# PSUM tag assignment for the FFN norm statistic and the alternating gate/up accumulators

A Trainium2 kernel in Tile, reviewed for correctness before it was run.

## The reference

~~~python
import math
import jax
import jax.numpy as jnp
from jax import lax
import numpy as np
D_MODEL = 2048
BATCH = 1
SEQ = 256
DEPTH = 2
HEAD_DIM = 128
N_GROUPS = 4
HEADS_PER_GROUP = D_MODEL // (N_GROUPS * HEAD_DIM)
GROUP_WIDTH = HEADS_PER_GROUP * HEAD_DIM
DIFF_QK_DIM = HEAD_DIM // 2
Q_BLOCK = 128
MOBA_BLOCK = 256
MOBA_TOPK = 3
MOBA_Q_CHUNK = 32
ROPE_THETA = 10000.0
NORM_EPS = 1e-6
DIFF_SUBLN_EPS = 1e-5
FFN_HIDDEN = -(-8 * D_MODEL // (3 * 256)) * 256
SPLIT_SIZES = (GROUP_WIDTH, GROUP_WIDTH, GROUP_WIDTH, HEADS_PER_GROUP,
               GROUP_WIDTH, GROUP_WIDTH, GROUP_WIDTH,
               GROUP_WIDTH, GROUP_WIDTH, GROUP_WIDTH,
               GROUP_WIDTH, GROUP_WIDTH, GROUP_WIDTH)
IN_COLS = sum(SPLIT_SIZES)
kernel_name = 'hybrid_parallel_heads_fox_moba_diff_stickbreak'
def _rmsnorm(x, g, eps=NORM_EPS):
    xf = x.astype(jnp.float32)
    y = xf * lax.rsqrt(jnp.mean(xf * xf, axis=-1, keepdims=True) + eps)
    return (y * g.astype(jnp.float32)).astype(x.dtype)
def _rope_tables(s_len, dim):
    inv = 1.0 / (ROPE_THETA ** (jnp.arange(0, dim, 2, dtype=jnp.float32) / dim))
    ang = jnp.arange(s_len, dtype=jnp.float32)[:, None] * inv[None, :]
    return jnp.cos(ang), jnp.sin(ang)
def _apply_rope(x, cos, sin):
    x1, x2 = jnp.split(x.astype(jnp.float32), 2, axis=-1)
    out = jnp.concatenate([x1 * cos - x2 * sin, x2 * cos + x1 * sin], axis=-1)
    return out.astype(x.dtype)
def _heads(a):
    b, s, w = a.shape
    return a.reshape(b, s, w // HEAD_DIM, HEAD_DIM).transpose(0, 2, 1, 3)
def _merge(a):
    b, h, s, d = a.shape
    return a.transpose(0, 2, 1, 3).reshape(b, s, h * d)
def _to_blocks(a, blk):
    b, h, s, d = a.shape
    return a.reshape(b, h, s // blk, blk, d).transpose(2, 0, 1, 3, 4)
def _from_blocks(o):
    n, b, h, blk, d = o.shape
    return o.transpose(1, 2, 0, 3, 4).reshape(b, h, n * blk, d)
def _split_cols(z):
    points = [int(p) for p in np.cumsum(SPLIT_SIZES)[:-1]]
    return jnp.split(z, points, axis=-1)
def _forgetting_attention(q, k, v, f_logit):
    s_len, d = q.shape[2], q.shape[3]
    nq = s_len // Q_BLOCK
    c = jnp.cumsum(jax.nn.log_sigmoid(f_logit.astype(jnp.float32)), axis=-1)
    kpos = jnp.arange(s_len)
    scale = d ** -0.5
    def one_block(args):
        qb, cb, q0 = args
        qpos = q0 + jnp.arange(Q_BLOCK)
        logits = jnp.einsum('bhqd,bhkd->bhqk', qb, k).astype(jnp.float32) * scale
        logits = logits + cb[..., :, None] - c[..., None, :]
        logits = jnp.where(kpos[None, :] <= qpos[:, None], logits, -jnp.inf)
        p = jax.nn.softmax(logits, axis=-1)
        return jnp.einsum('bhqk,bhkd->bhqd', p.astype(v.dtype), v)
    c_blocks = c.reshape(c.shape[0], c.shape[1], nq, Q_BLOCK).transpose(2, 0, 1, 3)
    out = lax.map(one_block, (_to_blocks(q, Q_BLOCK), c_blocks, jnp.arange(nq) * Q_BLOCK))
    return _from_blocks(out)
def _moba_attention(q, k, v):
    b, h, s_len, d = q.shape
    n_kb = -(-s_len // MOBA_BLOCK)
    pad = n_kb * MOBA_BLOCK - s_len
    kb = jnp.pad(k, ((0, 0), (0, 0), (0, pad), (0, 0))).reshape(b, h, n_kb, MOBA_BLOCK, d)
    vb = jnp.pad(v, ((0, 0), (0, 0), (0, pad), (0, 0))).reshape(b, h, n_kb, MOBA_BLOCK, d)
    k_mean = jnp.mean(kb.astype(jnp.float32), axis=3)
    top_k = min(MOBA_TOPK, n_kb)
    n_sel = top_k + 1
    blk_ids = jnp.arange(n_kb)
    offs = jnp.arange(MOBA_BLOCK)
    bi = jnp.arange(b)[:, None, None, None]
    hi = jnp.arange(h)[None, :, None, None]
    scale = d ** -0.5
    def one_chunk(args):
        qc, q0 = args
        qpos = q0 + jnp.arange(MOBA_Q_CHUNK)
        own = qpos // MOBA_BLOCK
        own_b = jnp.broadcast_to(own[None, None, :, None], (b, h, MOBA_Q_CHUNK, 1))
        gate = jnp.einsum('bhqd,bhnd->bhqn', qc.astype(jnp.float32), k_mean)
        gate = jnp.where(blk_ids[None, :] < own[:, None], gate, -jnp.inf)
        _, top = lax.top_k(gate, top_k)
        sel = jnp.concatenate([top, own_b], axis=-1)
        slot_ok = jnp.concatenate([top < own_b, jnp.ones_like(own_b, dtype=bool)], axis=-1)
        k_sel = kb[bi, hi, sel]
        v_sel = vb[bi, hi, sel]
        logits = jnp.einsum('bhqd,bhqnkd->bhqnk', qc, k_sel).astype(jnp.float32) * scale
        kpos = sel[..., None] * MOBA_BLOCK + offs
        mask = slot_ok[..., None] & (kpos <= qpos[None, None, :, None, None])
        logits = jnp.where(mask, logits, -jnp.inf).reshape(b, h, MOBA_Q_CHUNK, n_sel * MOBA_BLOCK)
        p = jax.nn.softmax(logits, axis=-1).reshape(b, h, MOBA_Q_CHUNK, n_sel, MOBA_BLOCK)
        return jnp.einsum('bhqnk,bhqnkd->bhqd', p.astype(v_sel.dtype), v_sel)
    nq = s_len // MOBA_Q_CHUNK
    out = lax.map(one_chunk, (_to_blocks(q, MOBA_Q_CHUNK), jnp.arange(nq) * MOBA_Q_CHUNK))
    return _from_blocks(out)
def _differential_attention(q, k, v, lam, lam_init, g_sub, cos, sin):
    s_len = q.shape[2]
    nq = s_len // Q_BLOCK
    q1 = _apply_rope(q[..., :DIFF_QK_DIM], cos, sin)
    q2 = _apply_rope(q[..., DIFF_QK_DIM:], cos, sin)
    k1 = _apply_rope(k[..., :DIFF_QK_DIM], cos, sin)
    k2 = _apply_rope(k[..., DIFF_QK_DIM:], cos, sin)
    kpos = jnp.arange(s_len)
    scale = DIFF_QK_DIM ** -0.5
    def one_block(args):
        q1b, q2b, q0 = args
        qpos = q0 + jnp.arange(Q_BLOCK)
        causal = kpos[None, :] <= qpos[:, None]
        l1 = jnp.einsum('bhqd,bhkd->bhqk', q1b, k1).astype(jnp.float32) * scale
        l2 = jnp.einsum('bhqd,bhkd->bhqk', q2b, k2).astype(jnp.float32) * scale
        p1 = jax.nn.softmax(jnp.where(causal, l1, -jnp.inf), axis=-1)
        p2 = jax.nn.softmax(jnp.where(causal, l2, -jnp.inf), axis=-1)
        p = p1 - lam * p2
        return jnp.einsum('bhqk,bhkd->bhqd', p.astype(v.dtype), v)
    out = lax.map(one_block, (_to_blocks(q1, Q_BLOCK), _to_blocks(q2, Q_BLOCK), jnp.arange(nq) * Q_BLOCK))
    out = _from_blocks(out)
    return _rmsnorm(out, g_sub, DIFF_SUBLN_EPS) * (1.0 - lam_init)
def _stick_breaking_attention(q, k, v):
    s_len, d = q.shape[2], q.shape[3]
    nq = s_len // Q_BLOCK
    kpos = jnp.arange(s_len)
    scale = d ** -0.5
    def one_block(args):
        qb, q0 = args
        qpos = q0 + jnp.arange(Q_BLOCK)
        z = jnp.einsum('bhqd,bhkd->bhqk', qb, k).astype(jnp.float32) * scale
        strict = kpos[None, :] < qpos[:, None]
        log_beta = jax.nn.log_sigmoid(z)
        log_1m = jnp.where(strict, jax.nn.log_sigmoid(-z), 0.0)
        between = lax.cumsum(log_1m, axis=3, reverse=True) - log_1m
        a = jnp.where(strict, jnp.exp(log_beta + between), 0.0)
        return jnp.einsum('bhqk,bhkd->bhqd', a.astype(v.dtype), v)
    out = lax.map(one_block, (_to_blocks(q, Q_BLOCK), jnp.arange(nq) * Q_BLOCK))
    return _from_blocks(out)
def setup_inputs(seed: int = 0) -> dict:
    key = jax.random.key(seed)
    ks = jax.random.split(key, 16)
    f32 = jnp.float32
    def nrm(k, shape, scale):
        return jax.random.normal(k, shape, f32) * scale
    return {
        'x': nrm(ks[0], (BATCH, SEQ, D_MODEL), 1.0),
        'w_in': nrm(ks[1], (DEPTH, D_MODEL, IN_COLS), D_MODEL ** -0.5),
        'b_fgate': nrm(ks[2], (DEPTH, HEADS_PER_GROUP), 0.1),
        'w_out': nrm(ks[3], (DEPTH, D_MODEL, D_MODEL), D_MODEL ** -0.5),
        'diff_lq1': nrm(ks[4], (DEPTH, DIFF_QK_DIM), 0.1),
        'diff_lk1': nrm(ks[5], (DEPTH, DIFF_QK_DIM), 0.1),
        'diff_lq2': nrm(ks[6], (DEPTH, DIFF_QK_DIM), 0.1),
        'diff_lk2': nrm(ks[7], (DEPTH, DIFF_QK_DIM), 0.1),
        'diff_subln': 1.0 + nrm(ks[8], (DEPTH, HEAD_DIM), 0.02),
        'attn_norm': 1.0 + nrm(ks[9], (DEPTH, D_MODEL), 0.02),
        'w_gate': nrm(ks[10], (DEPTH, D_MODEL, FFN_HIDDEN), D_MODEL ** -0.5),
        'w_up': nrm(ks[11], (DEPTH, D_MODEL, FFN_HIDDEN), D_MODEL ** -0.5),
        'w_down': nrm(ks[12], (DEPTH, FFN_HIDDEN, D_MODEL), FFN_HIDDEN ** -0.5),
        'ffn_norm': 1.0 + nrm(ks[13], (DEPTH, D_MODEL), 0.02),
        'final_norm': 1.0 + nrm(ks[14], (D_MODEL,), 0.02),
    }
def reference(x, w_in, b_fgate, w_out, diff_lq1, diff_lk1, diff_lq2, diff_lk2, diff_subln,
              attn_norm, w_gate, w_up, w_down, ffn_norm, final_norm):
    s_len = x.shape[1]
    cos_full, sin_full = _rope_tables(s_len, HEAD_DIM)
    cos_half, sin_half = _rope_tables(s_len, DIFF_QK_DIM)
    for l in range(DEPTH):
        h = _rmsnorm(x, attn_norm[l])
        z = jnp.einsum('bsd,dc->bsc', h, w_in[l])
        (fq, fk, fv, fg, mq, mk, mv, dq, dk, dv, sq, sk, sv) = _split_cols(z)
        fox = _forgetting_attention(_heads(fq), _heads(fk), _heads(fv),
                                    (fg + b_fgate[l]).transpose(0, 2, 1))
        moba = _moba_attention(_apply_rope(_heads(mq), cos_full, sin_full),
                               _apply_rope(_heads(mk), cos_full, sin_full), _heads(mv))
        lam_init = 0.8 - 0.6 * math.exp(-0.3 * l)
        lam = (jnp.exp(jnp.sum(diff_lq1[l].astype(jnp.float32) * diff_lk1[l].astype(jnp.float32)))
               - jnp.exp(jnp.sum(diff_lq2[l].astype(jnp.float32) * diff_lk2[l].astype(jnp.float32)))
               + lam_init)
        diff = _differential_attention(_heads(dq), _heads(dk), _heads(dv), lam, lam_init,
                                       diff_subln[l], cos_half, sin_half)
        sb = _stick_breaking_attention(_heads(sq), _heads(sk), _heads(sv))
        mixed = jnp.concatenate([_merge(fox), _merge(moba), _merge(diff), _merge(sb)], axis=-1)
        x = x + jnp.einsum('bsc,cd->bsd', mixed, w_out[l])
        h = _rmsnorm(x, ffn_norm[l])
        act = jax.nn.silu(jnp.einsum('bsd,df->bsf', h, w_gate[l])) * jnp.einsum('bsd,df->bsf', h, w_up[l])
        x = x + jnp.einsum('bsf,fd->bsd', act, w_down[l])
    return _rmsnorm(x, final_norm)
_drawn_inputs = setup_inputs
def setup_inputs(seed=0):
    import zlib
    import numpy as np
    out = dict(_drawn_inputs(seed))
    spreads = {}
    factors = {'b_fgate': 4.133, 'diff_subln': 5.739, 'ffn_norm': 3.142, 'final_norm': 2.795}
    for name, (base, spread) in spreads.items():
        noise = np.random.default_rng([zlib.crc32(name.encode()), seed]).standard_normal(out[name].shape)
        drawn = base * np.exp(spread * noise) if base else spread * noise
        out[name] = jnp.asarray(drawn.astype(out[name].dtype))
    for name, factor in factors.items():
        out[name] = (out[name] * factor).astype(out[name].dtype)
    return out
~~~

## The kernel before

This version passed the check below.

Parts that the change does not touch are left out, as marked.

~~~python
import math
from collections import deque
from contextlib import ExitStack
import numpy as np
import concourse.bass as bass
import concourse.tile as tile
from concourse import mybir
from concourse._compat import with_exitstack
F32 = mybir.dt.float32
F32R = mybir.dt.float32r
BF16 = mybir.dt.bfloat16
AF = mybir.ActivationFunctionType
ALU = mybir.AluOpType
AX = mybir.AxisListType.X
PSUM = bass.MemoryType.PSUM
P = 128
D = 2048
S = 256
DEPTH = 2
WARM = 9
NH = 4
HD = 128
GW = NH * HD
NJ = D // P
FFN = 5632
NF = FFN // P
GC = 512
NFC = FFN // GC
EPS = 1e-6
SUB_EPS = 1e-5
NEG = -3.0e38
ORDER = ("diff", "moba", "fox", "sb")
# ... lines 33 to 47 left out
C_COS = {"moba": 0, "diff": 512}
C_ID = 1024
C_ONE = C_ID + P
C_U = C_ONE + P
C_SL = C_U + P
C_KEEP = C_SL + P
C_TRI = C_KEEP
C_NU = C_TRI + P
C_NONE = C_NU + P
C_MQ = C_NONE + P
C_MK = C_MQ + P
C_ALL = C_MK + P
def constants():
    c = np.zeros((P, C_ALL), np.float32)
    pos = np.arange(S, dtype=np.float32)
    for name, dim in (("moba", HD), ("diff", HD // 2)):
# ... lines 64 to 66 left out
        c[:, C_COS[name]:C_COS[name] + S] = np.tile(np.cos(ang).T, (r, 1))
        c[:, C_COS[name] + S:C_COS[name] + 2 * S] = np.tile(np.sin(ang).T, (r, 1))
# ... lines 69 to 77 left out
V_GA, V_GF, V_WF, V_SUB, V_B, V_LAM = 0, 16, 32, 96, 97, 104
V_LAYER = V_LAM + 4 * 64
V_FIN = DEPTH * V_LAYER
V_ALL = V_FIN + 16
# ... lines 82 to 113 left out
                order = np.concatenate([HEAD0[g] * P + np.arange(GW) for g in ORDER])
                put(inp["w_out"][l], order[what[2] * 256:what[2] * 256 + 256], np.arange(what[1] * GC, what[1] * GC + GC), GC)
            elif kind == "ffn":
                c = slice(what[1] * GC, what[1] * GC + GC)
                for n, name in enumerate(("w_gate", "w_up")):
                    blocks[at:at + NJ, :, n * GC:n * GC + GC] = inp[name][l][:, c][pd].reshape(NJ, P, GC)
                at += NJ
            elif kind == "down":
                put(inp["w_down"][l], pf, slice(what[1] * GC, what[1] * GC + GC), GC)
            else:
                put(inp["w_down"][l], pf, pd[what[1] * 256:what[1] * 256 + 256], 256)
    vec[:, V_FIN:V_FIN + 16] = inp["final_norm"][pd].reshape(16, P).T
    return {"x_t": x_t, "vec": vec, "w": blocks, "consts": constants()}
OUT_ORDER = [(0, kb) for kb in range(6)] + [(1, 0), (1, 1), (0, 6), (0, 7)] + [(1, kb) for kb in range(2, 8)]
OUT_ORDER += [(c, kb) for c in range(2, 4) for kb in range(8)]
def plan():
    out = []
    for l in range(DEPTH):
        for g in ORDER:
            pairs = [("pair", (l, g, which, hp), 4) for which in ("q", "k") for hp in range(2)]
            v = [("v", (l, g), 8)]
            out += v + pairs if g == ORDER[0] else pairs + v
        out += [("out", (l, c, kb), 1) for c, kb in OUT_ORDER]
        out += [("ffn", (l, c), NJ) for c in range(NFC)]
        out += [("down", (l, c), NFC * 2) for c in range(3)]
        out += [("last", (l, c), NFC) for c in (6, 7)]
    return out
@with_exitstack
def trunk(ctx: ExitStack, tc: tile.TileContext, x_t, vec, w, consts, y_t):
    nc = tc.nc
    V, A, G, T = nc.vector, nc.scalar, nc.gpsimd, nc.tensor
    cp = ctx.enter_context(tc.tile_pool(name="cp", bufs=1))
    big = ctx.enter_context(tc.tile_pool(name="big", bufs=1))
    wp = ctx.enter_context(tc.tile_pool(name="wp", bufs=3))
    tp = ctx.enter_context(tc.tile_pool(name="tp", bufs=2))
    ps = ctx.enter_context(tc.tile_pool(name="ps", bufs=4, space=PSUM))
    dr = ctx.enter_context(tc.tile_pool(name="dr", bufs=2, space=bass.MemoryType.DRAM))
    ctx.enter_context(tc.manual_schedule())
    n_blocks = sum(n for _, _, n in plan())
    raws, halves = {}, {}
    RAW, SPLIT = 4, 3
    def load(b):
        raws[b] = wp.tile([P, 1024], F32, name=f"raw{b}", tag="raw", bufs=RAW)
        nc.sync.dma_start(raws[b], w[b])
    def split_parts(b, parts=1):
        raw = raws.pop(b)
        hi = wp.tile([P, 1024], F32R, name=f"hi{b}", tag="hi", bufs=SPLIT)
        lo = wp.tile([P, 1024], F32R, name=f"lo{b}", tag="lo", bufs=SPLIT)
        n = 1024 // parts
        for i in range(parts):
            c = slice(i * n, i * n + n)
            A.activation(hi[:, c], raw[:, c], AF.Copy)
            V.tensor_tensor(lo[:, c], raw[:, c], hi[:, c].bitcast(F32), op=ALU.subtract)
            yield
        halves[b] = (hi, lo)
    def split(b):
        for _ in split_parts(b):
            pass
    vecs = cp.tile([P, V_ALL], F32, name="vecs")
    x_all = big.tile([P, NJ, S], F32, name="x_all")
    xs = [x_all[:, j] for j in range(NJ)]
    con = cp.tile([P, C_KEEP], F32, name="con")
    con_in = big.tile([P, C_ALL - C_KEEP], F32, name="con_in", tag="t13")
    nc.scalar.dma_start(vecs[:, :V_GF], vec[:, :V_GF])
    beside = {b: [(x_all[:, 2 * b:2 * b + 2], x_t[:, 2 * b:2 * b + 2])] for b in range(1, NJ // 2)}
    for b, (to, of, c0, c1) in enumerate([(con, consts, C_ID, C_KEEP), (con, consts, 512, C_ID), (con, consts, 0, 512),
                                          (vecs, vec, V_GF, V_ALL)]):
        beside[NJ // 2 + b] = [(to[:, c0:c1], of[:, c0:c1])]
    beside[NJ // 2 + 4] = [(con_in, consts[:, C_KEEP:])]
    raws[0] = wp.tile([P, 1024], F32, name="raw0", tag="raw", bufs=RAW)
    for j in range(2):
        nc.sync.dma_start(xs[j], x_t[:, j])
        nc.sync.dma_start(raws[0][:, j * 512:j * 512 + 512], w[0][:, j * 512:j * 512 + 512])
    loaded, done_split = 1, 0
    def run_ahead(b):
        nonlocal loaded, done_split
        while done_split < min(b + SPLIT, n_blocks):
            while loaded < min(done_split + RAW, n_blocks):
                for to, of in beside.get(loaded, ()):
                    nc.sync.dma_start(to, of)
                load(loaded)
                loaded += 1
            if done_split < NJ // 2:
                parts = split_parts(done_split, 1 if done_split else 2)
                for j in range(2 * done_split, 2 * done_split + 2):
                    halves_of_x(j, vcol(0, V_GA + j))
                    next(parts, None)
                for _ in parts:
                    pass
            else:
                split(done_split)
            done_split += 1
    def cst(at, n=P):
        return con[:, at:at + n]
    ident = cst(C_ID)
    id_bf = cp.tile([P, P], BF16, name="id_bf")
    mq_bf = cp.tile([P, P], BF16, name="mq_bf")
    mk_bf = cp.tile([P, P], BF16, name="mk_bf")
    con_r = cp.tile([P, 4, P], F32R, name="con_r")
    tri_r, nu_r, none_r, one_r = (con_r[:, n] for n in range(4))
    def vcol(l, at, n=1):
        return vecs[:, l * V_LAYER + at:l * V_LAYER + at + n]
    evacs, background, spare = deque(), deque(), deque()
    def step(queue):
        if queue:
            try:
                next(queue[0])
            except StopIteration:
                queue.popleft()
                return step(queue)
    def tick():
        step(evacs)
        step(background)
        step(spare)
    def finish(steps):
        while True:
            try:
                next(steps)
            except StopIteration as e:
                return e.value
    def drain(queue):
        while queue:
            step(queue)
    xh = {}
    state = {}
    def new_norm():
        state["acc"] = tp.tile([P, S], F32, name="acc", tag="acc", bufs=1)
    def square_sum(j):
        if j == 0:
            A.activation(state["acc"], xs[0], AF.Square)
        else:
            sq = tp.tile([P, S], F32, name="sq", tag="sq")
            A.activation(sq, xs[j], AF.Square)
            G.tensor_tensor(state["acc"], state["acc"], sq, op=ALU.add)
    def halves_of_x(j, gain, E=V):
        xh[j] = big.tile([P, 2 * S], F32R, name=f"xh{j}", tag=f"xh{j}")
        A.activation(xh[j][:, :S], xs[j], AF.Copy, scale=gain)
        E.scalar_tensor_tensor(xh[j][:, S:], xs[j], gain, xh[j][:, :S].bitcast(F32), op0=ALU.mult, op1=ALU.subtract)
    def inv_sqrt(out, v, n):
        t = tp.tile([P, 2, 8], F32, name="isq", tag="isq")
        A.activation(t[:, 0, :n], v, AF.Ln)
        A.activation(t[:, 0, :n], t[:, 0, :n], AF.Exp, scale=-0.5)
        V.tensor_tensor(t[:, 1, :n], t[:, 0, :n], t[:, 0, :n], op=ALU.mult)
        V.tensor_tensor(t[:, 1, :n], t[:, 1, :n], v, op=ALU.mult)
        V.tensor_scalar(t[:, 1, :n], t[:, 1, :n], -0.5, 1.5, op0=ALU.mult, op1=ALU.add)
        V.tensor_tensor(out, t[:, 0, :n], t[:, 1, :n], op=ALU.mult)
    def diag_product(cols):
        diag = tp.tile([P, 2, P], F32, name="diag", tag="diag", bufs=1)
        for t in range(2):
            V.tensor_scalar(diag[:, t], ident, cols[:, t:t + 1], None, op0=ALU.mult)
        yield
        pbc = ps.tile([P, 512], F32, name="pbc", tag="at")
        for t in range(2):
            T.matmul(pbc[:, t * P:(t + 1) * P], cst(C_ONE), diag[:, t], start=t == 0, stop=t == 1)
        return pbc
    def norm_steps():
        acc = state["acc"]
        yield
        pst = ps.tile([P, 512], F32, name="pss", tag="at")
        for t in range(2):
            T.matmul(pst[:, t:t + 1], acc[:, t * P:(t + 1) * P], cst(C_ONE, 1), start=t == 0, stop=t == 1)
        yield
        v = tp.tile([P, 2], F32, name="v", tag="nv")
        V.tensor_scalar(v, pst[:, :2], 1.0 / D, EPS, op0=ALU.mult, op1=ALU.add)
        rcol = tp.tile([P, 2], F32, name="rcol", tag="rcol")
        inv_sqrt(rcol, v, 2)
        state["rcol"] = rcol
    def attn_norm_steps(l):
        yield from norm_steps()
        pbc = yield from diag_product(state["rcol"])
        rbc = tp.tile([P, S], F32, name="rbc", tag="rbc", bufs=1)
        A.activation(rbc, pbc[:, :S], AF.Copy)
        state["rbc"] = rbc
        rope = tp.tile([P, 4, S], F32, name="rope", tag="back", bufs=1)
        for n in range(4):
            V.tensor_tensor(rope[:, n], con[:, n * S:(n + 1) * S], rbc, op=ALU.mult)
        state["rope"] = {"moba": (rope[:, 0], rope[:, 1]), "diff": (rope[:, 2], rope[:, 3])}
    block = 0
    def pair_product(src):
        nonlocal block
        out = ps.tile([P, 2, S], F32, name="pp", tag="mm")
        for kb in range(4):
            run_ahead(block)
            hi, lo = halves.pop(block)
            for kk in range(4):
                k = kb * 4 + kk
                xk = src[k]
                for c in range(2):
                    at = kk * 256 + c * P
                    T.matmul(out[:, c], hi[:, at:at + P], xk[:, S:], start=k == 0 and c == 0, stop=False)
                    T.matmul(out[:, c], lo[:, at:at + P], xk[:, :S], start=False, stop=False)
                    T.matmul(out[:, c], hi[:, at:at + P], xk[:, :S], start=False, stop=k == NJ - 1 and c == 1)
            block += 1
            tick()
        return out
    def v_product():
        nonlocal block
        outs = [ps.tile([P, GW], F32, name=f"pv{t}", tag="mm") for t in range(2)]
        for kb in range(8):
            rows_block(x_source, outs, kb, 8)
        return outs
    def x_source(k):
        while k not in xh:
            step(evacs)
        return xh[k]
    def rows_block(source, outs, kb, n_b):
        nonlocal block
        run_ahead(block)
        hi, lo = halves.pop(block)
        for kk in range(2):
            wh, wl = hi[:, kk * GC:(kk + 1) * GC], lo[:, kk * GC:(kk + 1) * GC]
            xk = source(2 * kb + kk)
            first, last = kb == 0 and kk == 0, kb == n_b - 1 and kk == 1
            for t in range(2):
                xhi, xlo = xk[:, t * P:(t + 1) * P], xk[:, S + t * P:S + (t + 1) * P]
                T.matmul(outs[t], xlo, wh, start=first, stop=False)
                T.matmul(outs[t], xhi, wl, start=False, stop=False)
                T.matmul(outs[t], xhi, wh, start=False, stop=last)
        block += 1
        tick()
    def gate_up_product(tag):
        nonlocal block
        outs = [[ps.tile([P, GC], F32, name=f"{n}{t}", tag=tag) for t in range(2)] for n in ("gate", "up")]
        for k in range(NJ):
            run_ahead(block)
            hi, lo = halves.pop(block)
            xk = x_source(k)
            for t in range(2):
                xhi, xlo = xk[:, t * P:(t + 1) * P], xk[:, S + t * P:S + (t + 1) * P]
                for st, wt, first, last in ((xlo, hi, k == 0, False), (xhi, lo, False, False), (xhi, hi, False, k == NJ - 1)):
                    for n in range(2):
                        T.matmul(outs[n][t], st, wt[:, n * GC:(n + 1) * GC], start=first, stop=last)
            block += 1
            tick()
        return outs
    def turn_steps(get):
        tr = tp.tile([P, 2, GC], F32, name="tr", tag="tr", bufs=1)
        for t in range(2):
            V.transpose(tr[:, t], get(t))
        yield
        mem = dr.tile([2, 4, 32, 4, P], F32, name="mem", tag="mem")
        nc.sync.dma_start(mem.rearrange("t i r g n -> (i r) t (g n)"), tr)
        yield
        yield
        back = tp.tile([P, 8, 4, 32], F32, name="back", tag="back", bufs=1)
        for g in range(4):
            nc.sync.dma_start(back[32 * g:32 * g + 32].rearrange("r a k n -> r a (k n)"),
                              mem[:, :, :, g].rearrange("t i r n -> r (t i) n"))
        yield
        yield
        return back.rearrange("p a k n -> p k a n")
    def product(sources, n_b, tags=("mm",), order=None, split_halves=True, done=None):
        nonlocal block
        outs = [None] * len(tags)
        for n, kb in order or [(n, kb) for kb in range(n_b) for n in range(len(tags))]:
            if kb == 0:
                outs[n] = [ps.tile([P, 2 * S], F32, name=f"po{c}", tag=tags[n]) for c in range(2)]
            run_ahead(block)
            hi, lo = halves.pop(block)
            for kk in range(4):
                k = kb * 4 + kk
                xk = sources(k)
                for c in range(2):
                    at = kk * 256 + c * P
                    end = k == 4 * n_b - 1
                    if split_halves:
                        T.matmul(outs[n][c], hi[:, at:at + P], xk, start=k == 0, stop=False)
                        T.matmul(outs[n][c][:, S:], lo[:, at:at + P], xk[:, :S], start=False, stop=end)
                    else:
                        o = outs[n][c][:, :S]
                        T.matmul(o, hi[:, at:at + P], xk[:, S:], start=k == 0, stop=False)
                        T.matmul(o, lo[:, at:at + P], xk[:, :S], start=False, stop=False)
                        T.matmul(o, hi[:, at:at + P], xk[:, :S], start=False, stop=end)
            block += 1
            if done and kb == n_b - 1:
                done(n, outs[n])
            tick()
        return outs
    heads = {}
    def tmp(n, shape, name, dtype=F32):
        return big.tile(shape, dtype, name=name, tag=f"t{n}")
    def rope_pair(name, out, hp, pp):
        cos, sin = state["rope"][name]
        both = tp.tile([P, 2, 2, S], F32, name="mcs", tag="tr", bufs=1)
        mc, ms = both[:, 0], both[:, 1]
        V.tensor_tensor(mc, pp, cos[:, None, :].to_broadcast([P, 2, S]), op=ALU.mult)
        V.tensor_tensor(ms, pp, sin[:, None, :].to_broadcast([P, 2, S]), op=ALU.mult)
        n = 64 if name == "moba" else 32
        yield
        for i in range(P // n):
            if i * n == 64:
                yield
            r = slice(i * n, (i + 1) * n)
            h = 2 * hp + i * n // 64
            to = 0 if name == "moba" else 64 * (i % 2)
            V.tensor_tensor(out[to:to + n, h], mc[r, 0], ms[r, 1], op=ALU.subtract)
            V.tensor_tensor(out[to + n:to + 2 * n, h], mc[r, 1], ms[r, 0], op=ALU.add)
    def plain_pair(out, hp, pp, scale):
        rbc = state["rbc"][:, None, :].to_broadcast([P, 2, S])
        if scale is None:
            V.tensor_tensor(out[:, 2 * hp:2 * hp + 2], pp, rbc, op=ALU.mult)
        else:
            V.scalar_tensor_tensor(out[:, 2 * hp:2 * hp + 2], pp, scale, rbc, op0=ALU.mult, op1=ALU.mult)
        yield
    def softmax_steps(scores, scale, p0, p1, rs, pair_scale=None):
        s0, s1 = scores
        mx = tp.tile([P, 8], F32, name="mx", tag="mx")
        n = 4 // len(s0)
        for i, s in enumerate(s0):
            V.tensor_reduce(mx[:, n * i:n * i + n], s, axis=AX, op=ALU.max, negate=True)
        for i in range(2):
            V.tensor_reduce(mx[:, 4 + 2 * i:6 + 2 * i], s1[i], axis=AX, op=ALU.max, negate=True)
        if scale != 1.0:
            V.tensor_scalar(mx, mx, scale, None, op0=ALU.mult)
        yield
        sums = tp.tile([P, 8], F32, name="sums", tag="sums")
# ... lines 430 to 437 left out
    def transpose_steps(p0, p1, units, t0, t1):
        a = ps.tile([P, 2, S], F32, name="pta", tag="at")
        b = ps.tile([P, 2, P], F32, name="ptb", tag="at")
# ... lines 441 to 448 left out
    def new_mixed(name, hp):
        i = HEAD0[name] // 2 + hp
        return big.tile([P, 2, 2 * S], F32R, name=f"mix{i}", tag=f"m{i}")
# ... lines 452 to 458 left out
    def pv_steps(name, t0, t1, ready):
        v = yield from wait_for(ready)
        outs = []
        for hp in range(2):
            o = ps.tile([P, 2, S], F32, name="po", tag="at")
            for i in range(2):
                h = 2 * hp + i
                T.matmul(o[:, i], v[:, 0, h * P:(h + 1) * P], t0[:, h], start=i == 0, stop=False)
                T.matmul(o[:, i, P:], v[:, 1, h * P:(h + 1) * P], t1[:, h], start=False, stop=i == 1)
            outs.append(o)
        yield
        for hp, o in enumerate(outs):
# ... lines 471 to 475 left out
    def gate_steps(l):
        for _ in range(22):
            yield
        acc = big.tile([P, NH, S], F32, name="gacc", tag="m6")
        wf = tp.tile([P, NJ, NH], F32, name="wf", tag="wf", bufs=1)
# ... lines 481 to 483 left out
        for j in range(NJ):
            for i in range(2):
# ... lines 486 to 489 left out
                else:
                    V.scalar_tensor_tensor(acc[:, h], xs[j], wf[:, j, h:h + 1], acc[:, h], op0=ALU.mult, op1=ALU.add)
                    t = tp.tile([P, S], F32, name="gt", tag="gt", bufs=1)
# ... lines 493 to 496 left out
    def gate_end_steps(l):
# ... lines 498 to 500 left out
        pf = ps.tile([P, 2, 256], F32, name="pf", tag="at")
# ... lines 502 to 506 left out
        f = tp.tile([P, 2, NH], F32, name="f", tag="f", bufs=1)
        e = tp.tile([P, 2, NH], F32, name="e", tag="e", bufs=1)
# ... lines 509 to 515 left out
        ls = tp.tile([P, 2, NH], F32, name="ls", tag="ls", bufs=1)
        V.scalar_tensor_tensor(ls, f, 0.0, e, op0=ALU.min, op1=ALU.subtract)
        hi = tp.tile([P, 2, NH], F32R, name="ls_hi", tag="ls_hi", bufs=1)
# ... lines 519 to 521 left out
    def fox_steps(l, q, k, ready):
# ... lines 523 to 532 left out
        s0 = ps.tile([P, NH, P], F32, name="s0", tag="at")
# ... lines 534 to 541 left out
        for n in range(2):
            s = ps.tile([P, 2, S], F32, name=f"s1{n}", tag="at")
# ... lines 544 to 549 left out
            for c in range(2):
                T.matmul(s[:, c, P:], id_bf, mq_bf, start=False, stop=c == 1)
            s1.append(s)
            yield
        rs = tp.tile([P, 8], F32, name="rs", tag="rs")
# ... lines 555 to 564 left out
    def moba_steps(l, q, k, ready):
# ... lines 566 to 568 left out
        rs = tp.tile([P, 8], F32, name="rs", tag="rs")
        yield from softmax_steps(scores, HD ** -0.5, p0, p1, rs)
        yield from finish_softmax("moba", p0, p1, rs, t0, t1, ready)
    def score_steps(units, banks):
        n = 4 // banks
        s0 = [ps.tile([P, n, P], F32, name=f"s0{i}", tag="at") for i in range(banks)]
# ... lines 575 to 582 left out
        s1 = [ps.tile([P, 2, S], F32, name=f"s1{i}", tag="at") for i in range(2)]
# ... lines 584 to 592 left out
    def diff_steps(l, q, k, ready):
        t0, t1 = tmp(10, [P, 4, S], "t0"), tmp(11, [P, 4, P], "t1")
        nlam = state["nlam", l]
        for hp in range(2):
# ... lines 597 to 599 left out
            rs = tp.tile([P, 8], F32, name="rs", tag="rs")
# ... lines 601 to 614 left out
        ss = tp.tile([P, 2, NH], F32, name="ss", tag="ss")
        po = []
        for t in range(2):
            o = ps.tile([P, NH, P], F32, name=f"on{t}", tag="at")
            for h in range(NH):
                vh = [v[:, c, h * P:(h + 1) * P] for c in range(2)]
                T.matmul(o[:, h], t0[:, h, t * P:(t + 1) * P], vh[0], start=h == 0, stop=t == 0 and h == NH - 1)
                if t:
                    T.matmul(o[:, h], t1[:, h], vh[1], start=False, stop=h == NH - 1)
            po.append(o)
        yield
        for t in range(2):
# ... lines 627 to 630 left out
        ro = tp.tile([P, 2, NH], F32, name="ro", tag="ro")
# ... lines 632 to 637 left out
        for hp in range(2):
            o = ps.tile([P, 2, S], F32, name="ot", tag="at")
# ... lines 640 to 648 left out
    def sb_steps(l, q, k, ready):
# ... lines 650 to 653 left out
        for i in range(2):
            z = ps.tile([P, 2, S], F32, name=f"z{i}", tag="at")
            for c in range(2):
                h = 2 * i + c
                T.matmul(z[:, c], k[:, h, :P], q[:, h], start=c == 0, stop=c == 1)
            z0.append(z)
        z1 = ps.tile([P, 4, P], F32, name="z1", tag="at")
        for h in range(NH):
# ... lines 662 to 701 left out
        A.activation(t1, z1, AF.Exp)
        yield
        yield from pv_steps("sb", t0, t1, ready)
    STEPS = {"fox": fox_steps, "moba": moba_steps, "diff": diff_steps, "sb": sb_steps}
    def setup_steps():
        while loaded < 16:
            yield
        V.tensor_copy(id_bf, ident)
        V.tensor_copy(mq_bf, con_in[:, C_MQ - C_KEEP:C_MQ - C_KEEP + P])
        V.tensor_copy(mk_bf, con_in[:, C_MK - C_KEEP:C_MK - C_KEEP + P])
        A.activation(con_r[:, :3], con_in[:, :3 * P].rearrange("p (n c) -> p n c", n=3), AF.Copy)
        A.activation(one_r, cst(C_ONE), AF.Copy)
        yield
        e = tp.tile([P, DEPTH, 2], F32, name="le", tag="le", bufs=1)
        for l in range(DEPTH):
            lv = vcol(l, V_LAM, 256).rearrange("p (a b d) -> p a b d", a=2, b=2)
            pr = tp.tile([P, 2, 64], F32, name="pr", tag="pr", bufs=1)
            V.tensor_tensor(pr, lv[:, :, 0], lv[:, :, 1], op=ALU.mult)
            V.tensor_reduce(e[:, l], pr, axis=AX, op=ALU.add)
        yield
        A.activation(e, e, AF.Exp)
        yield
        for l in range(DEPTH):
            init = 0.8 - 0.6 * math.exp(-0.3 * l)
            nl = cp.tile([P, 1], F32, name=f"nlam{l}")
            V.tensor_tensor(nl, e[:, l, 1:2], e[:, l, 0:1], op=ALU.subtract)
            V.tensor_scalar(nl, nl, -init, None, op0=ALU.add)
            state["nlam", l] = nl
            gs = cp.tile([P, 1], F32, name=f"gsub{l}")
            V.tensor_scalar(gs, vcol(l, V_SUB), 1.0 - init, None, op0=ALU.mult)
            state["gsub", l] = gs
        yield
    def first_squares():
        for j in range(NJ):
            square_sum(j)
            if j % 2:
                yield
    def attention(l):
        if l == 0:
            evacs.append(first_squares())
        evacs.append(attn_norm_steps(l))
        for n, name in enumerate(ORDER):
            at = 3 * (n % 2)
            qk = {"q": tmp(at, [P, NH, S], "q"), "k": tmp(at + 1, [P, NH, S], "k")}
            vt = tmp(at + 2, [P, 2, GW], "v")
            ready = {}
            def v_part():
                outs = v_product()
                if n:
                    drain(evacs)
                evacs.append(v_steps(vt, outs, ready))
                if n:
                    drain(evacs)
            def pairs():
                for which in ("q", "k"):
                    for hp in range(2):
                        pp = pair_product(xh)
                        if name in ("moba", "diff"):
                            evacs.append(rope_pair(name, qk[which], hp, pp))
                        else:
                            evacs.append(plain_pair(qk[which], hp, pp, HD ** -0.5 if which == "q" else None))
                evacs.append(mark(ready))
            if n == 0:
                if l == 0:
                    background.append(setup_steps())
                spare.append(gate_steps(l))
                v_part()
                pairs()
                background.append(group_steps(l, name, qk, ready))
            else:
                pairs()
                background.append(group_steps(l, name, qk, ready))
                v_part()
    def v_steps(vt, outs, ready):
        for t in range(2):
            A.activation(vt[:, t], outs[t], AF.Copy, scale=state["rcol"][:, t:t + 1])
        ready["v"] = vt
        yield
    def mark(ready):
        ready["qk"] = True
        yield
    def group_steps(l, name, qk, ready):
        while "qk" not in ready:
            yield
        yield from STEPS[name](l, qk["q"], qk["k"], ready)
    def add_to_x(c, po, gain):
        def use(j):
            if gain is not None:
                halves_of_x(j, gain(j))
            square_sum(j)
            if gain is None:
                A.activation(xs[j], xs[j], AF.Copy, scale=vecs[:, V_FIN + j:V_FIN + j + 1])
        for i in range(2):
            j = 2 * c + i
            t = tp.tile([P, S], F32, name="xt", tag="g")
            V.tensor_tensor(t, xs[j], po[i][:, S:], op=ALU.add)
            V.tensor_tensor(xs[j], t, po[i][:, :S], op=ALU.add)
            if i:
                use(j - 1)
            yield
        use(2 * c + 1)
        yield
    def add_turned(n, outs, gain):
        new = yield from turn_steps(lambda t: outs[t])
        of = x_all[:, 4 * n:4 * n + 4].rearrange("p k (a n) -> p k a n", n=32)
        V.tensor_tensor(of, of, new, op=ALU.add)
        for j in range(4 * n, 4 * n + 4):
            if gain is not None:
                halves_of_x(j, gain(j))
            square_sum(j)
            if gain is None:
                A.activation(xs[j], xs[j], AF.Copy, scale=vecs[:, V_FIN + j:V_FIN + j + 1])
            if j % 2:
                yield
    def out_projection(l):
        order = [HEAD0[g] + h for g in ORDER for h in range(NH)]
        new_norm()
        xh.clear()
        def source(k):
            if order[k] not in heads:
                drain(background)
            return heads[order[k]]
        outs = {}
        for n, kb in OUT_ORDER:
            if kb == 0:
                outs[n] = [ps.tile([P, GC], F32, name=f"po{t}", tag="mm") for t in range(2)]
            rows_block(source, outs[n], kb, 8)
            if kb == 7:
                evacs.append(add_turned(n, outs[n], lambda j: vcol(l, V_GF + j)))
        heads.clear()
    def ffn(l):
        act = {}
        def act_steps(c, gates, ups):
            mul = []
            for t in range(2):
                r = state["rcol"][:, t:t + 1]
                g = tp.tile([P, GC], F32, name="g", tag="g")
                A.activation(g, gates[t], AF.Silu, scale=r)
                V.scalar_tensor_tensor(g, ups[t], r, g, op0=ALU.mult, op1=ALU.mult)
                mul.append(g)
            yield
            new = yield from turn_steps(lambda t: mul[t])
            for i in range(2):
                n = 2 * c + i
                a = big.tile([P, 2, 2 * S], F32R, name=f"act{n}", tag=f"m{n}" if n < 8 else f"t{n - 8}")
                ah, al = (a[:, :, h * S:(h + 1) * S].rearrange("p k (a n) -> p k a n", n=32) for h in range(2))
                A.activation(ah, new[:, 2 * i:2 * i + 2], AF.Copy)
                V.tensor_tensor(al, new[:, 2 * i:2 * i + 2], ah.bitcast(F32), op=ALU.subtract)
                for k in range(2):
                    act[2 * n + k] = a[:, k]
                yield
        def source(k):
            while k not in act:
                step(evacs)
            return act[k]
        evacs.append(norm_steps())
        for c in range(NFC):
            evacs.append(act_steps(c, *gate_up_product(("mm", "at")[c % 2])))
        new_norm()
        xh.clear()
        last = l + 1 == DEPTH
        gain = None if last else lambda j: vcol(l + 1, V_GA + j)
        for n in range(3):
            outs = [ps.tile([P, GC], F32, name=f"po{t}", tag="mm") for t in range(2)]
            for kb in range(NF // 2):
                rows_block(source, outs, kb, NF // 2)
            evacs.append(add_turned(n, outs, gain))
        if last:
            A.activation(tp.tile([P, 1], F32, name="pre", tag="pre", bufs=1), cst(C_ONE, 1), AF.Sqrt)
        evacs.append(add_to_x(6, product(source, 11)[0], gain))
        if last:
            final_norm(product(source, 11, split_halves=False)[0])
        else:
            evacs.append(add_to_x(7, product(source, 11)[0], gain))
    def final_norm(po):
        drain(evacs)
        sums = ps.tile([P, 2], F32, name="sums_ps", tag="at")
        def add(sq, first, last):
            for t in range(2):
                T.matmul(sums[:, t:t + 1], sq[:, t * P:(t + 1) * P], cst(C_ONE, 1), start=first and t == 0,
                         stop=last and t == 1)
        add(state["acc"], True, False)
        for i in range(2):
            j = NJ - 2 + i
            V.tensor_tensor(xs[j], xs[j], po[i][:, :S], op=ALU.add)
            sq = tp.tile([P, S], F32, name="sq", tag="sq")
            A.activation(sq, xs[j], AF.Square)
            add(sq, False, i == 1)
        v = tp.tile([P, 2], F32, name="v", tag="nv")
        V.tensor_scalar(v, sums, 1.0 / D, EPS, op0=ALU.mult, op1=ALU.add)
        r = tp.tile([P, 2, 2], F32, name="rf", tag="rf", bufs=1)
        A.activation(r[:, 0], v, AF.Sqrt)
        for j in range(NJ - 2, NJ):
            A.activation(xs[j], xs[j], AF.Copy, scale=vecs[:, V_FIN + j:V_FIN + j + 1])
        V.reciprocal(r[:, 0], r[:, 0])
        V.tensor_tensor(r[:, 1], r[:, 0], r[:, 0], op=ALU.mult)
        V.scalar_tensor_tensor(r[:, 1], r[:, 1], -0.5, v, op0=ALU.mult, op1=ALU.mult)
        V.scalar_tensor_tensor(r[:, 0], r[:, 1], 1.5, r[:, 0], op0=ALU.add, op1=ALU.mult)
        pbc = finish(diag_product(r[:, 0]))
        rbc = tp.tile([P, S], F32, name="rbc", tag="rbc", bufs=1)
        A.activation(rbc, pbc[:, :S], AF.Copy)
        at = 0
        for n in (1, 1, 2, 2, 2, 2, 1, 1):
            for j in range(at, at + n):
                V.tensor_tensor(xs[j], xs[j], pbc[:, :S], op=ALU.mult)
            nc.sync.dma_start(y_t[:, at:at + n], x_all[:, at:at + n])
            at += n
        for j in range(at, NJ, 2):
            for i in range(2):
                G.tensor_tensor(xs[j + i], xs[j + i], rbc, op=ALU.mult)
            nc.scalar.dma_start(y_t[:, j:j + 2], x_all[:, j:j + 2])
    zero = tp.tile([P, 2 * S], BF16, name="zero", tag="g")
    pre = tp.tile([P, 1], F32, name="pre", tag="pre", bufs=1)
    G.memset(pre, 0.0)
    A.activation(pre, pre, AF.Copy)
    V.memset(zero, 0.0)
    pz = ps.tile([P, 2 * S], F32, name="pz", tag="at")
    for n in range(WARM):
        T.matmul(pz, zero[:, :P], zero, start=n == 0, stop=n == WARM - 1)
    new_norm()
    for l in range(DEPTH):
        attention(l)
        out_projection(l)
        ffn(l)
def kernel(**inputs):
    import concourse.bacc as bacc
    from concourse.bass_utils import run_bass_kernel_spmd
    nc = bacc.Bacc("TRN2", target_bir_lowering=False, num_devices=1)
    arrays = lay_out({k: np.asarray(v) for k, v in inputs.items()})
    args = [nc.dram_tensor(n, a.shape, F32, kind="ExternalInput").ap() for n, a in arrays.items()]
    y = nc.dram_tensor("y_t", (P, NJ, S), F32, kind="ExternalOutput").ap()
    with tile.TileContext(nc) as tc:
        trunk(tc, *args, y)
    r = run_bass_kernel_spmd(nc, [arrays], core_ids=[0])
    got = r.results[0]["y_t"]
    out = np.empty((S, D), np.float32)
    out[:, turned(D)] = got.transpose(1, 0, 2).reshape(D, S).T
    return out[None]
~~~

## The change

The FFN's gate/up products alternate between the two four-bank PSUM tags, "mm" and "at". The change starts the alternation on "at", so the first chunk does not have to wait for the output projection's last "mm" accumulators to be evacuated. The eleventh chunk then also ends on "at", and the down projection finds "mm" already free. `norm_steps` takes a tag argument so that the FFN norm's row sums go to "mm" while "at" is fully held by the first chunk.

~~~diff
--- before.py
+++ after.py
@@ -265,12 +265,12 @@
         pbc = ps.tile([P, 512], F32, name="pbc", tag="at")
         for t in range(2):
             T.matmul(pbc[:, t * P:(t + 1) * P], cst(C_ONE), diag[:, t], start=t == 0, stop=t == 1)
         return pbc
-    def norm_steps():
+    def norm_steps(tag="at"):
         acc = state["acc"]
         yield
-        pst = ps.tile([P, 512], F32, name="pss", tag="at")
+        pst = ps.tile([P, 512], F32, name="pss", tag=tag)
         for t in range(2):
             T.matmul(pst[:, t:t + 1], acc[:, t * P:(t + 1) * P], cst(C_ONE, 1), start=t == 0, stop=t == 1)
         yield
         v = tp.tile([P, 2], F32, name="v", tag="nv")
@@ -853,11 +853,11 @@
         def source(k):
             while k not in act:
                 step(evacs)
             return act[k]
-        evacs.append(norm_steps())
+        evacs.append(norm_steps("mm"))
         for c in range(NFC):
-            evacs.append(act_steps(c, *gate_up_product(("mm", "at")[c % 2])))
+            evacs.append(act_steps(c, *gate_up_product(("at", "mm")[c % 2])))
         new_norm()
         xh.clear()
         last = l + 1 == DEPTH
         gain = None if last else lambda j: vcol(l + 1, V_GA + j)
~~~

## The check

The check is the build for the chip, then a run in the instruction-level simulator with its race detector on. The run must end, and the outputs must be finite and agree with the reference within bounds. The ways it can end:

A. it passes
B. a data race: two accesses to the same memory (SBUF, PSUM or DRAM) that nothing orders, a PSUM bank conflict among them
C. a semaphore race: a wait that different increments can meet, or an increment or clear that is not ordered with a wait and can change what the wait sees
D. deadlock or hang: instructions wait on each other for ever, whether the build finds the cycle, the simulator stops, or the run times out
E. NaN or inf turns up in an output or on the way
F. wrong values: finite, but they differ from the reference by more than the check allows
G. a read of memory that was never written or still holds another tile's data, or an access out of bounds
H. the build refuses the kernel: no space, an operand or instruction that the hardware rules do not allow, or a check of the builder such as low-precision accumulation
I. the chip stops the program with an error

## The review, before the run

**PSUM capacity.** `ps` has `bufs=4` and two tags, each tile at most one 2 KiB bank, so all 8 banks are in use. The change moves tiles between tags and adds none. `pss` is [P, 512] F32, one bank, so it fits an "mm" slot. Tile orders slot reuse.

**Chunk 0 on "at" (four tiles at k=0).** Every earlier "at" tile must have its readers emitted before these writes. `source` in `out_projection` calls `drain(background)` if a head is missing. The sb heads (k=12..15) are consumed at (0,6) and (0,7), well before the FFN. By then the z, transpose and pv banks have been read, and the attention norm's `pss` and `pbc` are long gone. PE waits only on work emitted earlier.

**State of `evacs` at the FFN boundary.** `add_turned` takes seven yielding calls.
- Entry n=2 is appended after (2,7). It runs calls 1 to 7 on ticks (3,0) to (3,6) and is popped on (3,7).
- Entry n=3 is appended after that tick, then `norm_steps("mm")`.
- In chunk 0, ticks k=0..6 run n=3's seven calls. Its transposes come at k=0 and `square_sum(15)` at k=6.
- The norm starts at k=7, emits the `pss` matmuls at k=8, and reads them with `V.tensor_scalar` at k=9.

**`pss` in "mm".** When it is first written, the "mm" banks hold only output-projection tiles. Their sole readers, `V.transpose(tr[:, t], get(t))`, were emitted by k=0. If `pss` had stayed on "at", it would have needed a fifth bank while chunk 0 holds all four, and PE would have blocked behind its own open groups. The tag argument avoids this. `attn_norm_steps` keeps the default "at", where chunk 10's banks are released by `act_steps(10)` early in the down projection.

**Chunk 1 on "mm".** It needs four slots. `pss` was read at chunk 0, k=9, and the transposes were emitted earlier, so nothing is circular.

**Later chunks.** `act_steps(c)` makes its PSUM reads in its first call, on the next chunk's k=0 tick, and finishes within nine ticks of sixteen. Chunk c+2 therefore finds its tag free.

**Down projection.** Chunk 10 is even, so it now sits on "at", and "mm" last held chunk 9, read during chunk 10. Down n=0 and n=1 take two free banks each, n=2 reuses n=0's, product 6 reuses n=1's, and product 7 reuses n=2's. Each has its evacuation emitted during the previous product. The next layer's `v_product` sees the same two "mm" pairs as before.

**Least trusted place: a queue cycle through `hi`/`lo`.** With `SPLIT = 3`, splitting block b+2 needs block b-1's matmuls. If those waited for a DVE evacuation queued behind that split, it would deadlock. At chunk 0 the matmuls' PSUM slots now depend only on older "at" readers. At down n=0 their PSUM slots no longer depend on `act_steps(10)`. Both edges are weaker than in the passing version.

**Accumulation bits.** `pss` uses `start=t == 0` for column 0 and then writes column 1 with its bit clear, which overwrites. It has its own bank, so its start cannot clear a gate/up group (the Trainium skill's "PSUM — Partial Sum Buffer": a start clears bits over the whole bank). Only `pst[:, :2]` is read, and both columns are written.

**Bank conflicts.** DVE transposes n=3's "mm" banks while PE writes "at" banks, so the banks differ.

**`rcol`.** `act_steps(0)` reads `state["rcol"]` on chunk 1's first tick. The FIFO `evacs` finished the norm at chunk 0, k=9.

**Final norm.** `sums` and `pbc` on "at" follow `drain(evacs)`, so "at" is free.

**Numerics.** Operands, order and dtypes are unchanged; only the bank differs.

Chances: A 95%, B 0.5%, C 0.5%, D 2.5%, E 0.3%, F 0.5%, G 0.3%, H 0.3%, I 0.1%.

Forecast: A

## The result

The version passed the check. It also gave the right result on a Trainium2 chip.

## An earlier try

An earlier version of this change deadlocked:

~~~text
DeadlockException: Deadlock detected!
Tile pss_4368 (needed by I-4369, InstMatmult from kernel.py::274) is waiting for a slot of tag 'at' of pool 'ps' (bufs=4); all of that tag's slots are held by gate0_4167, gate1_4168, up0_4169, up1_4170.
Tile raw144_4417 (needed by I-4418, InstDMACopy from kernel.py::157) is waiting for a slot of tag 'raw' of pool 'wp' (bufs=4); all of that tag's slots are held by raw140_4332, raw141_4350, raw142_4371, raw143_4399.
If the tiles on a line above must be live at the same time, raise bufs= for their tag or give some of them another tag.
  line 933, in kernel: with tile.TileContext(nc) as tc:
~~~

From that version to this one:

~~~diff
--- before.py
+++ after.py
@@ -260,22 +260,22 @@
     def diag_product(cols):
         diag = tp.tile([P, 2, P], F32, name="diag", tag="diag", bufs=1)
         for t in range(2):
             V.tensor_scalar(diag[:, t], ident, cols[:, t:t + 1], None, op0=ALU.mult)
         yield
         pbc = ps.tile([P, 512], F32, name="pbc", tag="at")
         for t in range(2):
             T.matmul(pbc[:, t * P:(t + 1) * P], cst(C_ONE), diag[:, t], start=t == 0, stop=t == 1)
         return pbc
-    def norm_steps():
+    def norm_steps(tag="at"):
         acc = state["acc"]
         yield
-        pst = ps.tile([P, 512], F32, name="pss", tag="at")
+        pst = ps.tile([P, 512], F32, name="pss", tag=tag)
         for t in range(2):
             T.matmul(pst[:, t:t + 1], acc[:, t * P:(t + 1) * P], cst(C_ONE, 1), start=t == 0, stop=t == 1)
         yield
         v = tp.tile([P, 2], F32, name="v", tag="nv")
         V.tensor_scalar(v, pst[:, :2], 1.0 / D, EPS, op0=ALU.mult, op1=ALU.add)
         rcol = tp.tile([P, 2], F32, name="rcol", tag="rcol")
         inv_sqrt(rcol, v, 2)
         state["rcol"] = rcol
     def attn_norm_steps(l):
@@ -848,19 +848,19 @@
                 A.activation(ah, new[:, 2 * i:2 * i + 2], AF.Copy)
                 V.tensor_tensor(al, new[:, 2 * i:2 * i + 2], ah.bitcast(F32), op=ALU.subtract)
                 for k in range(2):
                     act[2 * n + k] = a[:, k]
                 yield
         def source(k):
             while k not in act:
                 step(evacs)
             return act[k]
-        evacs.append(norm_steps())
+        evacs.append(norm_steps("mm"))
         for c in range(NFC):
             evacs.append(act_steps(c, *gate_up_product(("at", "mm")[c % 2])))
         new_norm()
         xh.clear()
         last = l + 1 == DEPTH
         gain = None if last else lambda j: vcol(l + 1, V_GA + j)
         for n in range(3):
             outs = [ps.tile([P, GC], F32, name=f"po{t}", tag="mm") for t in range(2)]
             for kb in range(NF // 2):
~~~

## Which parts matter

Each of these was run through the same check:

- the change without its part at lines 857 to 859 (from `evacs.append(norm_steps())`) of the kernel before: passed the check

## Why

**What the change must keep true.** The FFN norm's row-sum bank `pss` is written while the first gate/up chunk is still accumulating. The chunk holds all four slots of its tag, so `pss` needs the other tag. Here chunk 0 takes "at" from `gate_up_product(("at", "mm")[c % 2])`, and `pss` takes "mm" from `norm_steps("mm")`. The kernel before had the same pairing with the names swapped.

**Where `pss` falls in code order.** `evacs` holds `add_turned` for n=3 and then the norm. `turn_steps` yields five times and `add_turned` twice more, so n=3 uses the ticks of chunk 0, k=0 to k=6. The norm's first call is at k=7, its matmuls are at k=8, and its `V.tensor_scalar(v, pst[:, :2], ...)` is at k=9.

**The slip that breaks it.** The earlier try swapped the chunk tags but left `norm_steps()` on "at".
- The holders come first: `gate0_4167`, `gate1_4168`, `up0_4169` and `up1_4170`, written from k=0 on.
- The waiter `pss_4368` comes later, in the tick after k=8.
- The holders are released by `act_steps`, which is appended only once `gate_up_product` returns. Its reads need the matmuls of k=9 to k=15, which stand behind the `pss` matmul in the PE's code order. That closes the cycle.

**The second line of the message fits this count.**
- Each layer has 96 attention blocks and 32 output blocks before its FFN, so layer 0's chunk 0 is blocks 128 to 143, and k=9 is block 137.
- With `SPLIT = 3`, the `hi` tile of block 140 needs the slot of block 137, which the blocked PE never frees.
- So block 140 is not split and `raw140` stays held. With `RAW = 4`, `raw144` then has no slot. The raw-buffer wait is a consequence of the PSUM cycle.

**Why "mm" is safe for `pss`.** Before chunk 1, "mm" holds, besides `pss` itself, only output-projection tiles. Their reader is `V.transpose(tr[:, t], get(t))`, and the last pair is transposed at chunk 0, k=0. Of the PE's work, that read needs only output-projection matmuls. Chunk 1 needs all four "mm" slots, and the read that frees `pss` was emitted at k=9 of chunk 0.

**Why the later tags work out.**
- `act_steps(c)` reads its PSUM tiles in its first call, one chunk before the tag is needed again.
- There are eleven chunks, so chunk 10 is now on "at". The first call of `act_steps(10)` comes on the first tick of the down projection, long before the next attention norm or `final_norm` asks for "at".
- The down projection finds chunk 9's "mm" tiles already read during chunk 10.

**Numbers.** Operands, accumulation order and dtypes are unchanged. `pss` has a bank to itself, so its `start=t == 0` cannot clear the written-bits of an open gate/up group. Column 1 is overwritten because its bit was just cleared.

**What the evidence does not settle.** The run without the part at lines 857 to 859 leaves only a default argument, so it behaves like the kernel before and isolates nothing further. `norm_steps("mm")` with chunk 0 still on "mm" was not run; by the same count it would block in the mirror image. No timing is shown, so whether the change makes the kernel faster is open.

## On a chip

The version gave the right result on a Trainium2 chip, so for that run nothing is left open about correctness. In general the Trainium skill's "PSUM — Partial Sum Buffer" says two engines on one bank and quadrant at once raise an error and that cleared accumulate bits give wrong sums silently, so bank reuse deserves a chip run. Nothing shown gives the speed on the chip.

## The review in hindsight

The forecast was right. The deciding step was the count of `evacs` calls that placed the `pss` matmuls in chunk 0, k=8, joined to: "If `pss` had stayed on "at", it would have needed a fifth bank while chunk 0 holds all four, and PE would have blocked behind its own open groups." The earlier try's message names that waiter and those four holders, and its raw-block numbers agree with k=8.

Two points were weaker. The review gave "Least trusted place" to the `hi`/`lo` queue, but the tag of `pss` is what the earlier try got wrong, and the raw-buffer wait followed from it.

It also wrote: "Every earlier "at" tile must have its readers emitted before these writes". That is stricter than needed. In the kernel before, chunk 0 on "mm" reused the n=3 output banks, whose transposes were emitted only in the tick after its first matmuls, and that version passed. The thing to check for a deadlock is whether the releasing read depends, directly or through other queues, on work queued behind the waiter.

## What to carry to other kernels

When buffers are moved between tags, list every small tile first written while a large group holds all slots of a tag, and check that its own tag has a slot that frees without that group. Count generator calls to find the trip on which the small tile is written, then ask whether the release of the full tag depends, directly or through another engine's queue, on instructions queued behind that write. When a deadlock report names several tags, follow the queues to the first cycle, because a starved input buffer may be only its consequence.
